# A change to a kernel

A Trainium2 kernel in raw Bass. Each change is traced through the code before it is run; then its result is given, and at the end why.

## The inputs

From the reference program:

~~~python
D_MODEL = 2048
BATCH = 1
SEQ = 256
DEPTH = 1
CHUNK = 64
EPS = 1e-6
NEG_INF = -1e30
D_MIX = D_MODEL
DIFF_WIDTH = D_MIX // 2
GMLP_WIDTH = D_MIX - DIFF_WIDTH
DIFF_HEADS = 8
DIFF_QK_DIM = DIFF_WIDTH // DIFF_HEADS // 2
DIFF_V_DIM = 2 * DIFF_QK_DIM
ROPE_DIMS = DIFF_QK_DIM // 4
ROPE_THETA = 500000.0
Q_BLOCK = 128
GMLP_GROUPS = 8
GMLP_GROUP_CH = GMLP_WIDTH // GMLP_GROUPS
GMLP_LEN = 128
Q_COLS = DIFF_HEADS * 2 * DIFF_QK_DIM
K_COLS = DIFF_HEADS * 2 * DIFF_QK_DIM
V_COLS = DIFF_HEADS * DIFF_V_DIM
U_COLS = GMLP_WIDTH
Z_COLS = GMLP_WIDTH
IN_COLS = Q_COLS + K_COLS + V_COLS + U_COLS + Z_COLS
PEER_HEADS = 8
PEER_N_KEYS = 128
PEER_N_EXPERTS = PEER_N_KEYS * PEER_N_KEYS
PEER_QUERY_DIM = 256
PEER_HALF = PEER_QUERY_DIM // 2
PEER_TOPK = 16
PEER_TOKEN_BLOCK = 128
kernel_name = "hymba_diffattn_gmlp_peer_block"
_drawn_inputs = setup_inputs
def setup_inputs(seed: int = 0) -> dict:
    key = jax.random.key(seed)
    ks = jax.random.split(key, 20)
    f32 = jnp.float32
    nrm = lambda k, shape, s: jax.random.normal(k, shape, f32) * s
    gain = lambda k, shape: 1.0 + 0.02 * jax.random.normal(k, shape, f32)
    return {
        "x": jax.random.normal(ks[0], (BATCH, SEQ, D_MODEL), f32),
        "mix_norm_g": gain(ks[1], (DEPTH, D_MODEL)),
        "w_in": nrm(ks[2], (DEPTH, D_MODEL, IN_COLS), D_MODEL ** -0.5),
        "lambda_q1": nrm(ks[3], (DEPTH, DIFF_QK_DIM), 0.1),
        "lambda_k1": nrm(ks[4], (DEPTH, DIFF_QK_DIM), 0.1),
        "lambda_q2": nrm(ks[5], (DEPTH, DIFF_QK_DIM), 0.1),
        "lambda_k2": nrm(ks[6], (DEPTH, DIFF_QK_DIM), 0.1),
        "subln_g": gain(ks[7], (DEPTH, DIFF_V_DIM)),
        "gmlp_z_norm_g": gain(ks[8], (DEPTH, GMLP_WIDTH)),
        "gmlp_w_s": nrm(ks[9], (DEPTH, GMLP_GROUPS, GMLP_LEN, GMLP_LEN), GMLP_LEN ** -0.5),
        "gmlp_b_s": gain(ks[10], (DEPTH, GMLP_GROUPS, GMLP_LEN)),
        "gmlp_out_g": gain(ks[11], (DEPTH, GMLP_WIDTH)),
        "w_out": nrm(ks[12], (DEPTH, D_MIX, D_MODEL), D_MIX ** -0.5),
        "ffn_norm_g": gain(ks[13], (DEPTH, D_MODEL)),
        "peer_w_q": nrm(ks[14], (DEPTH, D_MODEL, PEER_HEADS * PEER_QUERY_DIM), D_MODEL ** -0.5),
        "peer_sub_keys": nrm(ks[15], (DEPTH, PEER_HEADS, 2, PEER_N_KEYS, PEER_HALF), PEER_HALF ** -0.5),
        "peer_u": nrm(ks[16], (DEPTH, PEER_N_EXPERTS, D_MODEL), D_MODEL ** -0.5),
        "peer_v": nrm(ks[17], (DEPTH, PEER_N_EXPERTS, D_MODEL), 0.3),
        "final_norm_g": gain(ks[18], (D_MODEL,)),
    }
def setup_inputs(seed=0):
    import zlib
    import numpy as np
    out = dict(_drawn_inputs(seed))
    spreads = {}
    factors = {'lambda_q1': 3.294,
     'lambda_q2': 64.0,
     'subln_g': 12.623,
     'gmlp_z_norm_g': 21.557,
     'gmlp_b_s': 18.962,
     'gmlp_out_g': 10.647,
     'ffn_norm_g': 11.407,
     'final_norm_g': 8.046}
    for name, (base, spread) in spreads.items():
        noise = np.random.default_rng([zlib.crc32(name.encode()), seed]).standard_normal(out[name].shape)
        drawn = base * np.exp(spread * noise) if base else spread * noise
        out[name] = __import__('jax').numpy.asarray(drawn.astype(out[name].dtype))
    for name, factor in factors.items():
        out[name] = (out[name] * factor).astype(out[name].dtype)
    return out
~~~

## The kernel

This version passes the check below. Parts that the changes do not touch are left out, as marked.

~~~python
import math
import numpy as np
import concourse.bass as bass
from concourse import mybir
from contextlib import ExitStack
FP32 = mybir.dt.float32
FP32R = mybir.dt.float32r
U32 = mybir.dt.uint32
ALU = mybir.AluOpType
ACT = mybir.ActivationFunctionType
AX = mybir.AxisListType
P = 128
T, D = 256, 2048
TT = T // P
KT = D // P
HALF = D // 2
BANK = 512
HEADS, QK, VD = 8, 64, 128
# ... lines 19 to 23 left out
PH, TOPK, NKEYS = 8, 16, 128
HC = 2 * PH
FLOOR = -3.0e38
NEG = -1e30
UNIT = 1024
N_PROJ, N_OUT, N_WQ = 5 * KT, 2 * KT, 2 * HC
OUT0 = N_PROJ
WQ0 = OUT0 + N_OUT
WQ_END = WQ0 + N_WQ
RAW_SLOTS, HI_SLOTS, LO_SLOTS = 4, 4, 2
# ... lines 34 to 42 stand in the diff
Q_, K_, V_, Z_, U_ = range(5)
COLS = {Z_: 4096, U_: 3072, Q_: 0, K_: 1024, V_: 2048}
ATT0 = 3 * KT
COMBOS = TT * HEADS
# ... lines 47 to 49 left out
PIECES = HC + 2 + PH + 2 * 7 + 1
PLAIN = set(range(HC)) | set(range(HC + 2, HC + 2 + PH))
# ... lines 52 to 57 left out
ROWS_SAVED_AT, ROWS_BACK_AT = 32, 35
TOKB = 4
N_BATCH = ND // TOKB
SPREAD0 = 60
SPREAD_END = SPREAD0 + N_BATCH
FIRST_WEIGHTS_AT = SPREAD_END + 2
def piece_counts():
# ... lines 65 to 67 left out
        counts[j] = n
        plain[j] = n > 0 and all((k + i) % PIECES in PLAIN for i in range(n))
        k += n
    assert k == 2 * PIECES
# ... lines 72 to 80 stand in the diff
W_PAIRS = 3
OUT_ORDER = [(0, 0), (1, 0), (0, 1), (1, 1), (2, 0), (3, 0), (2, 1), (3, 1)]
def by_pool(n):
    return n < N_U and n % 2 == 1 and PLAIN_STEP.get((n - 5) // 2, False)
LOW_COUNT = {n: sum(by_pool(i) == by_pool(n) for i in range(n + 1)) for n in range(N_U)}
LOW_COUNT |= {n: LOW_COUNT[N_U - 2] + 1 + (n - N_U) // 2 + 1 for n in range(N_U, N_U + N_V)}
assert not by_pool(N_U - 2) and not by_pool(N_U - 1)
def gated(j):
    return min(ND, max(0, TOKB * (j + 1 - SPREAD0)))
def hybrid_peer_block(nc, x, w_in, w_out, wq_t, keys_t, u_t, peer_u, peer_v, ws_t, bs_t, gain_t, ffn_gain, z_gain,
                      final_gain, lambdas, rope, out):
    ctx = ExitStack()
    with ctx:
        base = (nc.sbuf_base + 63) // 64 * 64
        def at(name, off, shape, dt=FP32):
            return nc.alloc_sbuf_tensor_at(name, shape, dt, offset=base + off)
        def sem(name):
            return ctx.enter_context(nc.semaphore(name))
        KB = 1024
        store = at("store", 0, [P, NKEYS, ND])
        X = at("X", 0, [P, TT, D])
        GRP = at("GRP", 16 * KB, [P, 5, TT, HALF])
        MIX = at("MIX", 56 * KB, [P, TT, D])
        QT = at("QT", 72 * KB, [P, HEADS, T])
        KTr = at("KTr", 80 * KB, [P, HEADS, T])
        PR = at("PR", 88 * KB, [P, 2, 2, T])
        AM = at("AM", 92 * KB, [P, 2, T])
        AT = at("AT", 94 * KB, [P, 2, P])
# ... lines 109 to 112 left out
        SQX = at("SQX", 88 * KB, [P, TT, D])
        ZG = at("ZG", 184 * KB, [P, HALF])
        WST = at("WST", 192 * KB, [P, GROUPS, P])
# ... lines 116 to 118 left out
        QTQ = at("QTQ", 60 * KB, [P, HC, T])
        CAND = at("CAND", 60 * KB, [P, PH, TOPK, TOPK])
        EQ = at("EQ", 68 * KB, [P, PH, TOPK, TOPK])
        S16 = at("S16", 84 * KB, [P, TT, HC, TOPK])
        I16 = at("I16", 86 * KB, [P, TT, HC, TOPK], U32)
        I16F = at("I16F", 88 * KB, [P, TT, HC, TOPK])
        BEST = at("BEST", 90 * KB, [P, PH, TOPK])
        CI = at("CI", 90 * KB + 512, [P, PH, TOPK], U32)
# ... lines 127 to 139 stand in the diff
        FJ = at("FJ", 8 * KB, [P, HALF])
        OUTB = at("OUTB", 12 * KB, [P, DT, T])
        RAW = at("RAW", 144 * KB, [P, RAW_SLOTS, UNIT])
        LO = at("LO", 160 * KB, [P, LO_SLOTS, UNIT], FP32R)
        RING_RAW = at("RING_RAW", 144 * KB, [P, RING, UNIT])
        RING_LO = at("RING_LO", 144 * KB, [P, RING, UNIT], FP32R)
        V_RAW = at("V_RAW", 128 * KB, [P, V_RING, UNIT])
# ... lines 147 to 161 stand in the diff
        W1 = at("W1", XT0, [P, 2, 2, ND], FP32R)
        W2 = at("W2", XT0 + 16 * ND, [P, 2, 2, ND], FP32R)
        WHL = [W0, W1, W2]
        IDENT = small("IDENT", [P, P])
        IOTA = small("IOTA", [P, NKEYS])
# ... lines 167 to 173 stand in the diff
        LS = small("LS", [P, 2, 2])
        RL = small("RL", [P, 2, 2])
        GM = small("GM", [P, 3, PH])
        TMP = small("TMP", [P, ND])
        DOTS = small("DOTS", [P, 2, NG])
# ... lines 179 to 185 stand in the diff
        x_ready, small_ready = [sem(f"x_ready{i}") for i in range(2)], sem("small_ready")
        late_ready, sq_ready, inv_ready, xs_last = sem("late_ready"), sem("sq_ready"), sem("inv_ready"), sem("xs_last")
        gain_ready, row_scales = sem("gain_ready"), sem("row_scales")
# ... lines 189 to 208 left out
        keys_ready = sem("keys_ready")
# ... lines 210 to 213 left out
        v_ready = [sem(f"v_ready{i}") for i in range(V_RING)]
        top_ready, low_dve, low_pool = sem("top_ready"), sem("low_dve"), sem("low_pool")
        top_used, low_used = sem("top_used"), sem("low_used")
# ... lines 217 to 225 stand in the diff
        out_tr, out_added = sem("out_tr"), sem("out_added")
        scaled, act_scaled, gained = sem("scaled"), sem("act_scaled"), sem("gained")
        fg_ready, fin, stored = sem("fg_ready"), sem("fin"), sem("stored")
        v_view = peer_v.rearrange("(e j) d -> e j d", j=NKEYS)
        def raw_of(n):
            return RING_RAW[:, n % RING, :] if n < N_U else V_RAW[:, V_PLACE[(n - N_U) % V_RING], :]
        def low_of(n):
            return RING_LO[:, n % RING, :] if n < N_U else V_LO[:, V_PLACE[(n - N_U) % V_RING], :]
# ... lines 234 to 237 left out
        def landing(n):
            return ring_ready[n % RING] if n < N_U else v_ready[(n - N_U) % V_RING]
# ... lines 240 to 243 left out
        def _(sp):
# ... lines 245 to 248 left out
            sp.dma_start(X[:, 1, 0:HALF], x[P:T, 0:HALF]).then_inc(x_ready[0], 16)
            for n in range(KT):
                if n == 2:
                    for tt in range(TT):
                        sp.dma_start(X[:, tt, HALF:D], x[tt * P:(tt + 1) * P, HALF:D]).then_inc(x_ready[1], 16)
# ... lines 254 to 270 left out
            for n in range(N_U + N_V):
# ... lines 272 to 275 left out
                elif n < RING:
                    sp.wait_ge(used, WQ_END - RING + n + 1)
                elif v < RING:
                    sp.wait_ge(low_used, n - RING + 1)
                elif v < V_RING:
                    sp.wait_ge(low_used, N_U)
                else:
                    sp.wait_ge(low_used, n - V_RING + 1)
                if n < N_U:
                    j, half = divmod(n, 2)
                    src = u_t[j, :, half * UNIT:(half + 1) * UNIT]
                else:
                    half, j = divmod(v, NKEYS)
# ... lines 289 to 292 left out
            for tt, cols, done, count in stores:
                sp.wait_ge(done, count)
                sp.dma_start(out[tt * P:(tt + 1) * P, cols], X1R[:, tt, cols]).then_inc(stored, 16)
            sp.wait_ge(stored, 16 * len(stores))
        @block.gpsimd
        def _(pool):
            nc.gpsimd.memset(IDENT[:], 0.0).then_inc(consts, 1)
# ... lines 300 to 305 left out
            pool.wait_ge(used, 4)
            pool.dma_start(ROPE[:], rope).then_inc(small_ready, 16)
            pool.dma_start(LAMV[:].rearrange("p a b -> p (a b)"), lambdas.broadcast_to([P, 4 * QK])).then_inc(small_ready, 16)
            pool.wait_ge(used, 10)
            pool.dma_start(WST[:], ws_t).then_inc(late_ready, 16)
            pool.dma_start(BS[:], bs_t).then_inc(late_ready, 16)
            pool.wait_ge(used, 16)
            pool.dma_start(ZG[:], z_gain.broadcast_to([P, HALF])).then_inc(late_ready, 16)
# ... lines 314 to 317 left out
            for n in range(BESIDE0 + 1, BESIDE1, 2):
                pool.wait_ge(hi_ready, n + 1)
                pool.wait_ge(used, n - (LO_SLOTS - 1))
                nc.gpsimd.tensor_tensor(LO[:, n % 2, :], RAW[:, n % 4, :], HI[:, n % 4, :].bitcast(FP32),
                                        ALU.subtract).then_inc(lo_ready[n % 2], 1)
            pool.wait_ge(x1_ready, 8)
            for tt in range(TT):
                pool.dma_start(x1_dram[tt * P:(tt + 1) * P, :], X[:, tt, :]).then_inc(x1_saved, 16)
# ... lines 326 to 346 stand in the diff
                    .then_inc(low_pool, 1)
# ... lines 348 to 358 stand in the diff
                    low(2 * j + 5)
                if j == ROWS_SAVED_AT:
                    pool.wait_ge(spk, 1)
# ... lines 362 to 381 stand in the diff
            assert not late
            pool.wait_ge(fg_ready, 16 * D // BANK)
            for tt in range(TT):
                pool.wait_ge(sums, 6 + tt + 1)
                nc.gpsimd.tensor_tensor(X1R[:, tt, 0:HALF], X1R[:, tt, 0:HALF], FG[:, 0:HALF], ALU.mult).then_inc(gained, 1)
        @block.scalar
        def _(act):
            def hi_part(slot):
                nc.scalar.activation(HI[:, slot, :], RAW[:, slot, :], ACT.Copy).then_inc(hi_ready, 1)
            def hi(n):
                act.wait_ge(raw_ready[n % 4], 16 * (n // RAW_SLOTS + 1))
                if n >= HI_SLOTS:
                    act.wait_ge(used, n - (HI_SLOTS - 1))
                hi_part(n % 4)
            def hi_at(it, per, u):
                act.wait_ge(raw_ready[u % 4], it * (4 * per) + 16 * (u // 4 + 1))
                act.wait_ge(used, it * per + (u - (HI_SLOTS - 1)))
# ... lines 399 to 405 left out
            def root(count, dst):
                act.wait_ge(means, count)
                nc.scalar.activation(dst, dst, ACT.Sqrt).then_inc(roots, 1)
            def transposed_hi(kp, bank, count, gain):
                act.wait_ge(tr_done, count)
                for k in (2 * kp, 2 * kp + 1):
                    src = PS[:, bank, (k % 2) * T:(k % 2 + 1) * T]
                    ins = nc.scalar.activation(xT[:, k, 0, :], src, ACT.Copy, scale=GT[:, gain, k:k + 1])
                ins.then_inc(tr_hi, 1)
            act.dma_start(X[:, 0, 0:HALF], x[0:P, 0:HALF]).then_inc(x_ready[0], 16)
            act.wait_ge(consts, 3)
            nc.scalar.activation(SS[:, 4:5], IDENT[:, 0:1], ACT.Copy).then_inc(warm, 1)
# ... lines 418 to 425 left out
            def copy_out(g):
                act.wait_ge(row_scales, 1)
                for tt in range(TT):
                    for c in range(2):
                        act.wait_ge(used, KT * (g + 1))
# ... lines 431 to 433 left out
            def heads_out(b):
                act.wait_ge(qk_tr, b + 1)
                nc.scalar.activation((QT, KTr)[b // 4][:, 2 * (b % 4):2 * (b % 4) + 2, :],
                                     PS[:, b, :].rearrange("p (a b) -> p a b", a=2), ACT.Copy).then_inc(qk_out, 1)
            def exps(c):
# ... lines 439 to 442 left out
                for m in range(2):
                    ins = nc.scalar.activation(PR[:, c % 2, m, 0:keys], PS[:, m, 0:keys], ACT.Exp,
# ... lines 445 to 523 left out
            nc.scalar.activation(XS[:, 1, HALF:D], X[:, 1, HALF:D], ACT.Copy, scale=SS[:, 9:10]).then_inc(xs_last, 1)
# ... lines 525 to 531 left out
            def top(n):
                act.wait_ge(landing(n), 16 * landings(n))
                if n < HI_SLOTS:
                    act.wait_ge(used, WQ_END - HI_SLOTS + n + 1)
# ... lines 536 to 538 left out
                nc.scalar.activation(HI[:, n % HI_SLOTS, :], raw_of(n), ACT.Copy).then_inc(top_ready, 1)
            def gelu(j):
                act.wait_ge(summed, j + 1)
# ... lines 542 to 545 left out
                if t < ND:
                    nc.scalar.activation(store[:, j, t:ND], TMP[:, t:ND], ACT.Gelu_apprx_tanh)
                nc.scalar.activation(TMP[:, 0:t], TMP[:, 0:t], ACT.Gelu_apprx_tanh).then_inc(gelus, 1)
            def first_scores_out(o):
                tt = TILE_ORDER[o]
                for b in range(4):
                    act.wait_ge(sc_done, 4 * o + b + 1)
                    nc.scalar.activation(SC[:, tt, 4 * b:4 * b + 4, :],
                                         PS[:, 4 + b, :].rearrange("p (a b) -> p a b", b=NKEYS), ACT.Copy).then_inc(sc_out, 1)
            def picks_to_rows(o):
                tt = TILE_ORDER[o]
                act.wait_ge(picks_tr, o + 1)
                rows = S0 if tt else P
                nc.scalar.activation(EG[:, :, tt * P:tt * P + rows],
                                     PS[:, 7 - o, 0:3 * P].rearrange("p (a b) -> p a b", b=P)[:, :, 0:rows], ACT.Copy)                    .then_inc(picks_out, 1)
            def low_half_out(j):
# ... lines 562 to 568 stand in the diff
            def put_gates(b):
                if b == 0:
                    act.wait_ge(spk_saved, 16)
                act.wait_ge(g_mul, b + 1)
                j0, t0 = SPREAD0 + b, b * TOKB
                nc.scalar.activation(store[:, j0:NKEYS, t0:t0 + TOKB],
                                     PS[:, G_BANK + b % 2, 0:TOKB * NKEYS].rearrange("p (t j) -> p j t", t=TOKB)[:, j0:NKEYS, :],
                                     ACT.Copy).then_inc(g_put, 1)
            def weights_hi(q):
                j = 2 * q % NKEYS
                if q >= W_PAIRS:
                    act.wait_ge(low_used, N_U + 2 * (q - W_PAIRS) + 2)
                if 2 * q < NKEYS:
                    act.wait_ge(g_mul, N_BATCH)
                    act.wait_ge(g_done, N_BATCH)
                    if j + 1 >= SPREAD0:
                        act.wait_ge(landed, j + 1 - SPREAD0 + 1)
                if q == 1:
                    act.wait_ge(low_used, N_U - 1)
                nc.scalar.activation(WHL[q % W_PAIRS][:, :, 0, :], store[:, j:j + 2, :], ACT.Copy).then_inc(w_hi, 1)
# ... lines 589 to 609 left out
            for v in range(N_V):
# ... lines 611 to 614 left out
                if v == LAST_DOT:
                    act.wait_ge(dots, 1)
                    nc.scalar.activation(DOTS[:, 0, :], DOTS[:, 0, :], ACT.Gelu_apprx_tanh).then_inc(dots_gelu, 1)
            nc.scalar.activation(GM[:, 2, 0:1], GM[:, 1, 0:1], ACT.Sqrt).then_inc(warm, 1)
            for i in range(DT):
                act.wait_ge(flushed, DT + i + 1)
# ... lines 621 to 641 left out
        def _(dve):
# ... lines 643 to 664 left out
            def transposed_lo(kp, bank, count, gain):
                dve.wait_ge(tr_hi, count)
                for k in (2 * kp, 2 * kp + 1):
                    src = PS[:, bank, (k % 2) * T:(k % 2 + 1) * T]
                    hi_part = xT[:, k, 0, :].bitcast(FP32)
                    ins = v.scalar_tensor_tensor(xT[:, k, 1, :], src, GT[:, gain, k:k + 1], hi_part,
# ... lines 671 to 692 left out
            def rotate(g, tt):
                rows = GRP[:, g, tt, :].rearrange("p (b d) -> p b d", d=QK)
# ... lines 695 to 803 left out
            def residual(g, b):
                tt, c = divmod(b, 2)
                cols = slice(g * UNIT + c * BANK, g * UNIT + (c + 1) * BANK)
# ... lines 807 to 817 left out
            def row_scale(tt, halves):
# ... lines 819 to 821 left out
                for half in range(halves):
                    cols = slice(half * HALF, (half + 1) * HALF)
# ... lines 824 to 861 left out
            def choice(o):
# ... lines 863 to 900 left out
                v.tensor_tensor(gates, gates, GM[:, 1, :].unsqueeze(2).broadcast_to([P, PH, TOPK]), ALU.mult).then_inc(picks, 1)
                if not o:
# ... lines 903 to 906 left out
                    v.tensor_copy(SPK[:, 2, :].bitcast(FP32), ROWS[:, 2]).then_inc(spk, 1)
# ... lines 908 to 915 left out
            def low_pair(v):
                if v >= N_V:
                    return
                n = N_U + v
# ... lines 920 to 928 left out
            def sum_halves(j):
                dve.wait_ge(low_used, 2 * j + 2)
                dve.wait_ge(copied, j + 1)
# ... lines 932 to 939 stand in the diff
                dve.wait_ge(g_done, b)
                v.tensor_tensor(ONE1[:], IOTA[:].unsqueeze(1).broadcast_to([P, TOKB, NKEYS]),
                                EG[:, 0, b * TOKB:(b + 1) * TOKB].unsqueeze(2).broadcast_to([P, TOKB, NKEYS]), ALU.is_equal)
                for i in range(TOKB):
                    t = b * TOKB + i
                    ins = v.tensor_scalar(ONE2[:, 4 * i:4 * i + 4, :], IOTA[:].rearrange("p (q c) -> p q c", q=4),
                                          EG[:, 1, t:t + 1], EG[:, 2, t:t + 1], ALU.is_equal, ALU.mult)
                ins.then_inc(ones, 1)
            def apply_gates(b):
                dve.wait_ge(g_done, b + 1)
                j0, t0 = SPREAD0 + b, b * TOKB
                dve.wait_ge(gelus, j0)
                part = store[:, 0:j0, t0:t0 + TOKB]
                v.tensor_tensor(part, part, PS[:, G_BANK + b % 2, 0:TOKB * NKEYS]
                                .rearrange("p (t j) -> p j t", t=TOKB)[:, 0:j0, :], ALU.mult).then_inc(g_mul, 1)
            def land(j):
                dve.wait_ge(gelus, j + 1)
                dve.wait_ge(g_put, min(N_BATCH, j + 1 - SPREAD0))
                t = gated(j)
                v.tensor_tensor(store[:, j, 0:t], store[:, j, 0:t], TMP[:, 0:t], ALU.mult).then_inc(landed, 1)
            def half_rows(k):
# ... lines 961 to 978 stand in the diff
                j, pair = 2 * q % NKEYS, WHL[q % W_PAIRS]
                v.tensor_tensor(pair[:, :, 1, :], store[:, j:j + 2, :], pair[:, :, 0, :].bitcast(FP32),
                                ALU.subtract).then_inc(w_lo, 1)
# ... lines 982 to 984 left out
            for j in range(NKEYS):
# ... lines 986 to 1003 left out
                if j in HALF_STEPS:
                    half_rows(HALF_STEPS.index(j))
                if j == FIRST_WEIGHTS_AT:
                    weights_lo(0)
            def flush(half, i, dst):
                dve.wait_ge(half_done, DT * half + i + 1)
                v.tensor_reduce(dst[:, i, 0:ND], PS[:, V_BANKS[i], 0:2 * ND].rearrange("p (a t) -> p t a", a=2), AX.X, ALU.add)\
                    .then_inc(flushed, 1)
            for u in range(N_V):
# ... lines 1013 to 1015 left out
                    low_pair(u + 4)
                if u == NKEYS - 1:
                    for i in range(DT):
# ... lines 1019 to 1026 stand in the diff
                        dve.wait_ge(dots_gelu, 1)
                        link(v.tensor_tensor(DOTS[:, 0, :], DOTS[:, 0, :], PK4[:, 2, :].bitcast(FP32), ALU.mult))
                    half_rows(k)
                    if k == 2 * NG - 1:
                        dve.wait_ge(halves, 2 * NG)
                        v.tensor_tensor(DOTS[:, 0, :], DOTS[:, 0, :], DOTS[:, 1, :], ALU.add).then_inc(dots, 1)
            for i in range(DT):
                flush(1, i, OUTB)
            dve.wait_ge(x1_back, 16 * TT * D // BANK)
            def add_out(c, tt, count):
                dve.wait_ge(out_tr, count)
                cols = slice(c * BANK, (c + 1) * BANK)
                v.tensor_tensor(X1R[:, tt, cols], PS[:, V_BANKS[count - 1], :], X1R[:, tt, cols], ALU.add)\
# ... lines 1040 to 1042 left out
            dve.wait_ge(fg_ready, 16 * D // BANK)
# ... lines 1044 to 1050 left out
            def final_scale(tt, cols):
                dve.wait_ge(scaled, tt + 1)
                v.scalar_tensor_tensor(X1R[:, tt, cols], X1R[:, tt, cols], SS[:, 8 + tt:9 + tt], FG[:, cols],
                                       ALU.mult, ALU.mult).then_inc(fin, 1)
# ... lines 1055 to 1062 left out
        def _(pe):
            mm = nc.tensor.matmul
            def transpose_tiles(src, tiles, bank, tt):
                for k in tiles:
                    b = bank + (k - tiles[0]) // 2
                    last = nc.tensor.transpose(PS[:, b, (k % 2) * T + tt * P:(k % 2) * T + (tt + 1) * P],
                                               src[:, tt, k * P:(k + 1) * P], IDENT[:])
                    if tt == TT - 1 and k % 2:
                        last.then_inc(tr_done, 1)
            def row_unit(u, bank, high, low, first, last, low_ready, free=None):
                h, l = HI[:, u % 4, :], LO[:, u % 2, :]
                halves = [slice(c * BANK, (c + 1) * BANK) for c in range(2)]
                for tt in range(TT):
# ... lines 1076 to 1083 left out
                    for c in range(2):
                        ins = mm(banks[c], low(tt), h[:, halves[c]], start=False, stop=last and tt > 0)
# ... lines 1086 to 1090 left out
            def column_unit(u, bank, low_ready, ready=None):
                def tile(kk):
                    return (KT // 2) * (u % 2) + kk, slice(kk * P, (kk + 1) * P)
                def high_part(kk):
                    k, cols = tile(kk)
# ... lines 1096 to 1102 left out
                for kk in range(8):
                    k, cols = tile(kk)
# ... lines 1105 to 1121 left out
            def heads_transposed(b):
                g = (Q_, K_)[b // 4]
                pe.wait_ge(roped, 2 * g + 2)
                for h in (2 * (b % 4), 2 * (b % 4) + 1):
                    for tt in range(TT):
                        last = nc.tensor.transpose(PS[:, b, (h % 2) * T + tt * P:(h % 2) * T + (tt + 1) * P],
                                                   GRP[:, g, tt, h * P:(h + 1) * P], IDENT[:])
                last.then_inc(qk_tr, 1)
            def scores(c):
# ... lines 1131 to 1134 left out
                for m in range(2):
                    half = slice(QK * m, QK * (m + 1))
                    last = mm(PS[:, m, 0:keys], QT[half, h, tt * P:(tt + 1) * P], KTr[half, h, 0:keys],
                              start=True, stop=True)
                last.then_inc(scored, 1)
            def probs_transposed(c):
# ... lines 1141 to 1143 left out
                for kt in range(c // HEADS + 1):
                    last = nc.tensor.transpose(PS[:, 2, kt * P:(kt + 1) * P], AM[:, c % 2, kt * P:(kt + 1) * P], IDENT[:])
                last.then_inc(at_done, 1)
            def times_values(c):
# ... lines 1148 to 1151 left out
                for kt in range(tt + 1):
                    last = mm(PS[:, 3, 0:VD], AT[:, kt, :], GRP[:, V_, kt, h * VD:(h + 1) * VD],
# ... lines 1154 to 1196 left out
            def mix_positions():
                pe.wait_ge(consts, 4)
                pe.wait_ge(evac, 20)
                for tt in range(TT):
                    pe.wait_ge(z_ready, tt + 1)
                    for g in range(GROUPS):
                        last = mm(PS[:, 4 + 2 * tt + g // 4, (g % 4) * P:(g % 4 + 1) * P], WST[:, g, :],
# ... lines 1204 to 1227 left out
            for tt in range(TT):
                for k, n in ((KT - 2, WQ0 - 2), (KT - 1, WQ0 - 1)):
                    for c in range(2):
                        dst, cols = PS[:, 4 + 2 * tt + c, :], slice(c * BANK, (c + 1) * BANK)
                        mm(dst, x_part(k, 0)(tt), HI[:, n % 4, cols], start=False, stop=False)
                        mm(dst, x_part(k, 0)(tt), LO[:, n % 2, cols], start=False, stop=False)
                        ins = mm(dst, x_part(k, 1)(tt), HI[:, n % 4, cols], start=False, stop=k == KT - 1)
# ... lines 1235 to 1255 left out
            def spread(b):
# ... lines 1257 to 1259 left out
                for t in range(TOKB):
                    last = mm(PS[:, G_BANK + b % 2, t * NKEYS:(t + 1) * NKEYS].rearrange("p (q c) -> p q c", q=4),
# ... lines 1262 to 1264 left out
            def picks_transposed(o):
                pe.wait_ge(picks, o + 1)
                for r in range(3):
                    last = nc.tensor.transpose(PS[:, 7 - o, r * P:(r + 1) * P], ROWS[:, r, :], IDENT[:])
                last.then_inc(picks_tr, 1)
            def key_scores(o):
                tt = TILE_ORDER[o]
                if not o:
                    pe.wait_ge(tile_out, HC)
                    pe.wait_ge(keys_ready, 16 * 4)
                for b in range(4):
                    if o:
                        pe.wait_ge(sc_out, b + 1)
                    for c in range(4 * b, 4 * b + 4):
                        last = mm(PS[:, 4 + b, (c % 4) * NKEYS:(c % 4 + 1) * NKEYS], QTQ[:, c, tt * P:(tt + 1) * P],
                                  KEYS[:, c, :], start=True, stop=True)
                    last.then_inc(sc_done, 1)
            def low_wait(n):
                pe.wait_ge(low_pool if by_pool(n) else low_dve, LOW_COUNT[n])
            def score_high(n, kk):
                j, half = divmod(n, 2)
# ... lines 1286 to 1288 left out
            def score_low(n, kk):
                j, half = divmod(n, 2)
# ... lines 1291 to 1293 left out
            for n in range(N_U):
                j = n // 2
                pe.wait_ge(top_ready, n + 1)
                if n % 2 == 0:
                    if j < 2:
                        pe.wait_ge(tile_out, HC - 1 + j)
                    elif j >= S_BANKS:
                        pe.wait_ge(summed, j - S_BANKS + 1)
                for kk in range(DT):
                    ins = score_high(n, kk)
                ins.then_inc(top_used, 1)
                if n:
                    low_wait(n - 1)
                    for kk in range(DT):
                        ins = score_low(n - 1, kk)
                    ins.then_inc(low_used, 1)
# ... lines 1310 to 1314 left out
                if n % 2 and 0 <= j - 1 - SPREAD0 < N_BATCH:
                    spread(j - 1 - SPREAD0)
            low_wait(N_U - 1)
            for kk in range(DT):
                ins = score_low(N_U - 1, kk)
            ins.then_inc(low_used, 1)
            def value_high(v, i):
                return mm(PS[:, V_BANKS[i], 0:2 * ND].rearrange("p (a t) -> p a t", a=2),
                          HI[:, v % HI_SLOTS, i * P:(i + 1) * P], weights_of(v),
                          start=v % NKEYS == 0, stop=False)
# ... lines 1325 to 1330 stand in the diff
            for v in range(N_V):
                half, j = divmod(v, NKEYS)
                pe.wait_ge(top_ready, N_U + v + 1)
                if v % 2 == 0:
                    pe.wait_ge(w_lo, v // 2 + 1)
                for i in range(DT):
                    if v == 0 and V_BANKS[i] < S_BANKS:
                        pe.wait_ge(summed, NKEYS - S_BANKS + 1 + (V_BANKS[i] - NKEYS) % S_BANKS)
                    if v == NKEYS:
                        pe.wait_ge(flushed, i + 1)
                    ins = value_high(v, i)
                ins.then_inc(top_used, 1)
                if j:
                    low_wait(N_U + v - 1)
# ... lines 1345 to 1362 stand in the diff
            for g, (c, tt) in enumerate(OUT_ORDER):
                src, i0 = (OUTA, 4 * c) if c < 2 else (OUTB, 4 * c - DT)
                pe.wait_ge(rows_out, max(g + 1, i0 + 4))
                for i in range(4):
                    last = nc.tensor.transpose(PS[:, V_BANKS[g], i * P:(i + 1) * P], src[:, i0 + i, tt * P:(tt + 1) * P],
                                               IDENT[:])
                last.then_inc(out_tr, 1)
def kernel(**inputs):
# ... lines 1371 to 1374 left out
    ang = np.arange(T, dtype=np.float32)[:, None] * inv[None, :]
# ... lines 1376 to 1403 left out
~~~

## The check

Each version is built for the chip and then run in the instruction-level simulator with its race detector on. The run must end, and the outputs must be finite and agree with the reference within bounds. A version can fail by a data race, a semaphore race, a deadlock, NaN or inf, wrong values, a read of memory that it has not written, or a refusal by the build. The simulator fills memory that was never written with NaN and refuses most reads of bytes that still belong to an earlier tile.

## Change 1, to the kernel above

~~~diff
--- before.py
+++ after.py
@@ -34,9 +34,14 @@
 RING = 6
 V_RING = 10
 V_PLACE = [8, 9, 4, 5, 6, 7, 0, 1, 2, 3]
-NS, ND = 32, 224
-SLOTS, NG = 4, 32
-assert SLOTS * NS == P
+NA, NB_ = 32, 16
+NS = NA + NB_
+ND = T - NS
+GROUPS_A, GROUPS_B = P * NA // P, P * NB_ // P
+NG = GROUPS_A + GROUPS_B
+PICKS = PH * TOPK
+ROW_SLOTS = 3
+TMP_ROWS = 8
 S0 = ND - P
 N_U, N_V = 2 * NKEYS, 2 * NKEYS
 DT = HALF // P
@@ -72,9 +77,14 @@
     return counts, plain
 PIECE_COUNT, PLAIN_STEP = piece_counts()
 HALVES = 4 * NG
-HALF_STEPS = list(range(SPREAD0 + 2, SPREAD_END, 4)) + list(range(SPREAD_END, NKEYS - 2))
-HALF_UNITS = [1 + i * 248 // (HALVES - len(HALF_STEPS)) for i in range(HALVES - len(HALF_STEPS))]
+HALF_STEPS = list(range(40, SPREAD0, 3)) + list(range(SPREAD0, SPREAD_END, 2)) + list(range(SPREAD_END, NKEYS - 3))
+HALF_UNITS = [6 + i * 243 // (HALVES - len(HALF_STEPS)) for i in range(HALVES - len(HALF_STEPS))]
 LAST_DOT = HALF_UNITS[2 * NG - 1 - len(HALF_STEPS)]
+FIRST_B_DOT = HALF_UNITS[2 * GROUPS_A - len(HALF_STEPS)]
+FIRST_B_SUM = HALF_UNITS[2 * NG + 2 * GROUPS_A - len(HALF_STEPS)]
+SEL_A_AT = 2 * NKEYS - 4
+assert 0 < FIRST_B_DOT and LAST_DOT < NKEYS - 1 and FIRST_B_SUM >= NKEYS + 62
+GATHERED = {j: (ROW_SLOTS if j >= ROWS_BACK_AT else 0) + sum(i < j for i in HALF_STEPS) for j in range(NKEYS)}
 S_BANKS = 3
 G_BANK = 3
 V_BANKS = (5, 6, 7, 3, 4, 2, 0, 1)
@@ -127,13 +137,13 @@
         CIA = at("CIA", 91 * KB, [P, PH, TOPK], U32)
         CF = at("CF", 91 * KB + 512, [P, PH, TOPK])
         ROWS = at("ROWS", 92 * KB, [P, 3, PH * TOPK])
-        SPK = at("SPK", 94 * KB, [P, 3, SLOTS * NG], U32)
+        SPK = at("SPK", 94 * KB, [P, 3, PICKS], U32)
         KEYS = at("KEYS", 96 * KB, [P, HC, NKEYS])
         XT0 = 112 * KB
         xT = at("xT", XT0, [P, KT, 2, T], FP32R)
         HOLES = at("HOLES", XT0, [P, 2 * KT, T])[:, :, ND:T]
-        ONE2 = HOLES[:, 16:32, :]
-        TMPL = HOLES[:, 8:8 + ND // 32, :]
+        ONE2 = HOLES[:, 16:32, 0:32]
+        TMPL = HOLES[:, 16 - TMP_ROWS:16, 0:ND // TMP_ROWS]
         OUTA = at("OUTA", XT0 + 8 * KB, [P, DT, T])
         X1R = at("X1R", 20 * KB, [P, TT, D])
         FG = at("FG", 0, [P, D])
@@ -147,15 +157,20 @@
         V_LO = at("V_LO", 128 * KB, [P, V_RING, UNIT], FP32R)
         HI = at("HI", 168 * KB, [P, HI_SLOTS, UNIT], FP32R)
         X4 = at("X4", 184 * KB, [P, D])
+        X8 = at("X8", XT0 + 8 * KB, [P, D])
         ACC4 = at("ACC4", 184 * KB, [P, D])
-        PICKED = at("PICKED", 192 * KB, [P, D])
+        ACC8 = at("ACC8", 40 * KB, [P, D])
+        FGAIN = at("FGAIN", 192 * KB, [P, D])
+        PICKED = [at("PICKED0", 192 * KB, [P, HALF]), at("PICKED1", 196 * KB, [P, HALF]), at("PICKED2", 104 * KB, [P, HALF])]
+        PK4 = at("PK4", 108 * KB, [P, 3, NG], U32)
         off = [200 * KB]
         def small(name, shape, dt=FP32):
             n = 4 * int(np.prod(shape[1:]))
             t = at(name, off[0], shape, dt)
             off[0] += (n + 31) // 32 * 32
             return t
-        SEL = at("SEL", off[0] + 16 * ND, [P, NS])
+        SEL4 = at("SEL4", off[0] + 16 * ND, [P, NA])
+        SEL8 = at("SEL8", off[0] + 16 * ND + 4 * NA, [P, NB_])
         W0 = at("W0", off[0], [P, 2, 2, ND], FP32R)
         EG = small("EG", [P, 3, ND])
         ONE1 = small("ONE1", [P, TOKB, NKEYS])
@@ -167,7 +182,6 @@
         GT = small("GT", [P, 3, KT])
         BS = small("BS", [P, GROUPS])
         SS = small("SS", [P, 12])
-        PK4 = at("PK4", off[0], [P, 3, NG], U32)
         GS = small("GS", [P, 2, 3, TT, GROUPS])
         LAM = small("LAM", [P, 8])
         NB = small("NB", [P, 2, 2])
@@ -179,7 +193,8 @@
         PS = ctx.enter_context(nc.psum_tensor("PS", [P, 8, BANK], FP32))
         x1_dram = nc.dram_tensor("x1_spill", [T, D], FP32).ap()
         xs_dram = nc.dram_tensor("xs_spill", [NS, D], FP32).ap()
-        spk_dram = nc.dram_tensor("spk_spill", [NS, 3, SLOTS * NG], U32).ap()
+        xg_dram = nc.dram_tensor("xg_spill", [NS, D], FP32).ap()
+        spk_dram = nc.dram_tensor("spk_spill", [NS, 3, PICKS], U32).ap()
         raw_ready = [sem(f"raw_ready{i}") for i in range(RAW_SLOTS)]
         hi_ready, used = sem("hi_ready"), sem("used")
         lo_ready = [sem(f"lo_ready{i}") for i in range(LO_SLOTS)]
@@ -217,9 +232,10 @@
         summed, gelus, landed = sem("summed"), sem("gelus"), sem("landed")
         copied = sem("copied")
         ones, g_done, g_mul, g_put = sem("ones"), sem("g_done"), sem("g_mul"), sem("g_put")
-        xs_saved, x4_ready, x4_scaled = sem("xs_saved"), sem("x4_ready"), sem("x4_scaled")
+        xs_saved, fgain_ready, xs_back = sem("xs_saved"), sem("fgain_ready"), sem("xs_back")
+        x4_scaled, xg_saved, x4_ready, x8_ready = sem("x4_scaled"), sem("xg_saved"), sem("x4_ready"), sem("x8_ready")
         spk, spk_saved, spk_back = sem("spk"), sem("spk_saved"), sem("spk_back")
-        row_ready = [sem(f"row_ready{i}") for i in range(2)]
+        row_ready = [sem(f"row_ready{i}") for i in range(ROW_SLOTS)]
         halves, dots, dots_gelu, sel_ready = sem("halves"), sem("dots"), sem("dots_gelu"), sem("sel_ready")
         w_hi, w_lo, half_done, flushed = sem("w_hi"), sem("w_lo"), sem("half_done"), sem("flushed")
         rows_out = sem("rows_out")
@@ -326,21 +342,27 @@
             pool.wait_ge(rows_ready, 5)
             pool.wait_ge(xs_last, 1)
             pool.dma_start(xs_dram, XS[S0:P, TT - 1, :]).then_inc(xs_saved, 16)
-            pool.wait_ge(used, WQ0 + 4)
+            pool.wait_ge(used, WQ0 + 2)
             for half in range(2):
                 cols = slice(half * HALF, (half + 1) * HALF)
-                pool.dma_start(PICKED[:, cols], ffn_gain[:, cols].broadcast_to([P, HALF])).then_inc(x4_ready, 16)
+                pool.dma_start(FGAIN[:, cols], ffn_gain[:, cols].broadcast_to([P, HALF])).then_inc(fgain_ready, 16)
             pool.wait_ge(xs_saved, 16)
-            for s in range(SLOTS):
-                pool.wait_ge(used, WQ0 + 8 + 2 * s)
-                pool.dma_start(X4[s * NS:(s + 1) * NS, :], xs_dram).then_inc(x4_ready, 16)
-            for q in range(4):
-                pool.wait_ge(used, WQ0 + 16 + 2 * q)
-                pool.dma_start(KEYS[:, 4 * q:4 * q + 4, :], keys_t[:, 4 * q:4 * q + 4, :]).then_inc(keys_ready, 16)
-            pool.wait_ge(x4_ready, 16 * (SLOTS + 2))
+            pool.wait_ge(used, WQ0 + 6)
+            pool.dma_start(X4[0:NS, :], xs_dram).then_inc(xs_back, 16)
+            pool.wait_ge(fgain_ready, 16 * 2)
+            pool.wait_ge(xs_back, 16)
             for half in range(2):
                 cols = slice(half * HALF, (half + 1) * HALF)
-                nc.gpsimd.tensor_tensor(X4[:, cols], X4[:, cols], PICKED[:, cols], ALU.mult).then_inc(x4_scaled, 1)
+                nc.gpsimd.tensor_tensor(X4[0:NS, cols], X4[0:NS, cols], FGAIN[0:NS, cols], ALU.mult).then_inc(x4_scaled, 1)
+            pool.wait_ge(x4_scaled, 2)
+            pool.dma_start(xg_dram, X4[0:NS, :]).then_inc(xg_saved, 16)
+            for q in range(4):
+                pool.wait_ge(used, WQ0 + 14 + 2 * q)
+                pool.dma_start(KEYS[:, 4 * q:4 * q + 4, :], keys_t[:, 4 * q:4 * q + 4, :]).then_inc(keys_ready, 16)
+            pool.wait_ge(xg_saved, 16)
+            for r in range(P // NA):
+                pool.wait_ge(used, WQ0 + 22 + 2 * r)
+                pool.dma_start(X4[r * NA:(r + 1) * NA, :], xg_dram[0:NA, :]).then_inc(x4_ready, 16)
             def low(n):
                 pool.wait_ge(top_ready, n + 1)
                 nc.gpsimd.tensor_tensor(low_of(n), raw_of(n), HI[:, n % HI_SLOTS, :].bitcast(FP32), ALU.subtract)\
@@ -348,11 +370,12 @@
             def gather(k):
                 table = peer_u if k < 2 * NG else peer_v
                 g, half = k % (2 * NG) // 2, k % 2
-                if k >= 2:
-                    pool.wait_ge(halves, k - 1)
-                pool.indirect_dma_start(PICKED[:, half * HALF:(half + 1) * HALF], None,
+                if k >= ROW_SLOTS:
+                    pool.wait_ge(halves, k - ROW_SLOTS + 1)
+                pool.indirect_dma_start(PICKED[k % ROW_SLOTS][:], None,
                                         table.rearrange("e (a c) -> (e a) c", a=2),
-                                        bass.IndirectOffsetOnAxis(PK4[:, half, g:g + 1], 0)).then_inc(row_ready[half], 16)
+                                        bass.IndirectOffsetOnAxis(PK4[:, half, g:g + 1], 0))\
+                    .then_inc(row_ready[k % ROW_SLOTS], 16)
             for j in range(NKEYS):
                 if by_pool(2 * j + 5):
                     pool.wait_ge(low_dve, LOW_COUNT[2 * j + 4])
@@ -362,20 +385,27 @@
                     pool.dma_start(spk_dram, SPK[S0:P, :, :]).then_inc(spk_saved, 16)
                 if j == ROWS_BACK_AT:
                     pool.wait_ge(spk_saved, 16)
-                    for s in range(SLOTS):
-                        pool.dma_start(PK4[s * NS:(s + 1) * NS, :, :], spk_dram[:, :, s * NG:(s + 1) * NG])\
-                            .then_inc(spk_back, 16)
-            pool.wait_ge(spk_back, 16 * SLOTS)
-            pool.wait_ge(x4_scaled, 2)
-            for k in range(len(HALF_STEPS) + 2):
+                    for r in range(P // NA):
+                        pool.dma_start(PK4[r * NA:(r + 1) * NA, :, 0:GROUPS_A],
+                                       spk_dram[0:NA, :, r * GROUPS_A:(r + 1) * GROUPS_A]).then_inc(spk_back, 16)
+                    for r in range(P // NB_):
+                        pool.dma_start(PK4[r * NB_:(r + 1) * NB_, :, GROUPS_A:NG],
+                                       spk_dram[NA:NS, :, r * GROUPS_B:(r + 1) * GROUPS_B]).then_inc(spk_back, 16)
+                    pool.wait_ge(spk_back, 16 * (P // NA + P // NB_))
+                for k in range(GATHERED.get(j - 1, 0), GATHERED.get(j, 0)):
+                    gather(k)
+            for k in range(GATHERED[NKEYS - 1], len(HALF_STEPS) + ROW_SLOTS):
                 gather(k)
+            pool.wait_ge(low_used, N_U)
+            for r in range(P // NB_):
+                pool.dma_start(X8[r * NB_:(r + 1) * NB_, :], xg_dram[NA:NS, :]).then_inc(x8_ready, 16)
             late = [(X1R[:, tt, c * BANK:(c + 1) * BANK], x1_dram[tt * P:(tt + 1) * P, c * BANK:(c + 1) * BANK], x1_back)
                     for tt in range(TT) for c in range(D // BANK)]
             late += [(FG[:, c * BANK:(c + 1) * BANK], final_gain[:, c * BANK:(c + 1) * BANK].broadcast_to([P, BANK]), fg_ready)
                      for c in range(D // BANK)]
-            for k in range(len(HALF_STEPS) + 2, HALVES):
+            for k in range(len(HALF_STEPS) + ROW_SLOTS, HALVES):
                 gather(k)
-                if HALF_UNITS[k - 2 - len(HALF_STEPS)] >= NKEYS + 50 and late:
+                if HALF_UNITS[k - ROW_SLOTS - len(HALF_STEPS)] >= NKEYS + 50 and late:
                     pool.wait_ge(low_used, N_U + NKEYS + 44)
                     dst, src, done = late.pop(0)
                     pool.dma_start(dst, src).then_inc(done, 16)
@@ -562,7 +592,7 @@
                 act.wait_ge(low_used, 2 * j + 2)
                 if j:
                     act.wait_ge(summed, j)
-                nc.scalar.activation(TMPL, PS[:, j % S_BANKS, ND:2 * ND].rearrange("p (q c) -> p q c", c=32), ACT.Copy).then_inc(copied, 1)
+                nc.scalar.activation(TMPL, PS[:, j % S_BANKS, ND:2 * ND].rearrange("p (q c) -> p q c", q=TMP_ROWS), ACT.Copy).then_inc(copied, 1)
             def gates_exp(o):
                 act.wait_ge(best_ready, o + 1)
                 nc.scalar.activation(ROWS[:, 2, :], ROWS[:, 2, :], ACT.Exp).then_inc(gexp, 1)
@@ -932,8 +962,8 @@
                 if j > SPREAD0:
                     dve.wait_ge(landed, j - SPREAD0)
                 dst = store[:, j, :] if j < SPREAD0 else TMP[:]
-                v.tensor_tensor(dst.rearrange("p (q c) -> p q c", c=32),
-                                PS[:, j % S_BANKS, 0:ND].rearrange("p (q c) -> p q c", c=32), TMPL, ALU.add).then_inc(summed, 1)
+                v.tensor_tensor(dst.rearrange("p (q c) -> p q c", q=TMP_ROWS),
+                                PS[:, j % S_BANKS, 0:ND].rearrange("p (q c) -> p q c", q=TMP_ROWS), TMPL, ALU.add).then_inc(summed, 1)
             def one_hots(b):
                 if b == 0:
                     dve.wait_ge(picks_out, TT)
@@ -961,18 +991,23 @@
                 half = k % 2
                 g = k % (2 * NG) // 2
                 cols = slice(half * HALF, (half + 1) * HALF)
-                dve.wait_ge(row_ready[half], 16 * (k // 2 + 1))
+                rows = PICKED[k % ROW_SLOTS][:]
+                dve.wait_ge(row_ready[k % ROW_SLOTS], 16 * (k // ROW_SLOTS + 1))
                 if k < 2 * NG:
                     if k == 0:
-                        dve.wait_ge(x4_scaled, 2)
-                    ins = v.tensor_tensor_reduce(PICKED[:, cols], PICKED[:, cols], X4[:, cols], 1.0, 0.0, ALU.mult, ALU.add,
+                        dve.wait_ge(x4_ready, 16 * (P // NA))
+                    if k == 2 * GROUPS_A:
+                        dve.wait_ge(x8_ready, 16 * (P // NB_))
+                    x_rows = X4 if g < GROUPS_A else X8
+                    ins = v.tensor_tensor_reduce(rows, rows, x_rows[:, cols], 1.0, 0.0, ALU.mult, ALU.add,
                                                  DOTS[:, half, g:g + 1])
-                elif g == 0:
-                    ins = v.tensor_scalar(ACC4[:, cols], PICKED[:, cols], DOTS[:, 0, g:g + 1], None, ALU.mult)
                 else:
-                    dve.wait_ge(halves, k - 1)
-                    ins = v.scalar_tensor_tensor(ACC4[:, cols], PICKED[:, cols], DOTS[:, 0, g:g + 1], ACC4[:, cols],
-                                                 ALU.mult, ALU.add)
+                    acc = (ACC4 if g < GROUPS_A else ACC8)[:, cols]
+                    if g in (0, GROUPS_A):
+                        ins = v.tensor_scalar(acc, rows, DOTS[:, 0, g:g + 1], None, ALU.mult)
+                    else:
+                        dve.wait_ge(halves, k - 1)
+                        ins = v.scalar_tensor_tensor(acc, rows, DOTS[:, 0, g:g + 1], acc, ALU.mult, ALU.add)
                 ins.then_inc(halves, 1)
             def weights_lo(q):
                 dve.wait_ge(w_hi, q + 1)
@@ -1019,8 +1054,9 @@
                         flush(0, i, OUTA)
                 if u == 0:
                     dve.wait_ge(ones, N_BATCH)
-                    v.tensor_reduce(SEL[:], IDENT[:].rearrange("p (s t) -> p t s", s=SLOTS), AX.X, ALU.add)\
-                        .then_inc(sel_ready, 1)
+                    for sel, n in ((SEL4, NA), (SEL8, NB_)):
+                        v.tensor_reduce(sel[:], IDENT[:].rearrange("p (s t) -> p t s", t=n), AX.X, ALU.add)\
+                            .then_inc(sel_ready, 1)
                 if u in HALF_UNITS:
                     k = len(HALF_STEPS) + HALF_UNITS.index(u)
                     if k == 2 * NG:
@@ -1325,6 +1361,12 @@
             def value_low(v, i):
                 return mm(PS[:, V_BANKS[i], 0:ND], low_of(N_U + v)[:, i * P:(i + 1) * P],
                           weights_of(v)[:, 0, :], start=False, stop=v % NKEYS == NKEYS - 1)
+            def gathered_out(i, acc, sel, at0, n):
+                for h in range(2):
+                    d = (1 - h) * DT + i
+                    c = 2 * ND + h * NS + at0
+                    ins = mm(PS[:, V_BANKS[i], c:c + n], acc[:, d * P:(d + 1) * P], sel[:], start=False, stop=True)
+                return ins
             pe.wait_ge(picks_out, TT)
             pe.wait_ge(g_mul, N_BATCH)
             pe.wait_ge(g_put, N_BATCH)
@@ -1345,18 +1387,19 @@
                     for i in range(DT):
                         ins = value_low(v - 1, i)
                     ins.then_inc(low_used, 1)
+                if v == SEL_A_AT:
+                    pe.wait_ge(sel_ready, 2)
+                    pe.wait_ge(halves, HALVES - 2 * GROUPS_B)
+                    for i in range(DT):
+                        gathered_out(i, ACC4, SEL4, 0, NA)
                 if j == NKEYS - 1:
                     low_wait(N_U + v)
                     for i in range(DT):
                         ins = value_low(v, i)
                         if half:
                             if i == 0:
-                                pe.wait_ge(sel_ready, 1)
                                 pe.wait_ge(halves, HALVES)
-                            for h in range(2):
-                                d = (1 - h) * DT + i
-                                ins = mm(PS[:, V_BANKS[i], 2 * ND + h * NS:2 * ND + (h + 1) * NS],
-                                         ACC4[:, d * P:(d + 1) * P], SEL[:], start=True, stop=True)
+                            ins = gathered_out(i, ACC8, SEL8, NA, NB_)
                         ins.then_inc(half_done, 1)
                     pe.wait_ge(half_done, DT * (half + 1))
                     pe.sem_inc(low_used, 1)
~~~

### Trace

1. Hunks in order.
   - Constants: NA=32, NB_=16, NS=48, ND=208; GROUPS_A=32, GROUPS_B=16, NG=48; three row slots; TMP_ROWS=8.
   - Schedules: HALVES=192, new HALF_STEPS and HALF_UNITS, FIRST_B_DOT, FIRST_B_SUM, SEL_A_AT=252, GATHERED.
   - SBUF: ONE2 and TMPL recut; X8 added at XT0+8 KB, ACC8 at 40 KB, FGAIN at 192 KB; PICKED becomes three 4 KB buffers; PK4 moves to 108 KB; SEL becomes SEL4 and SEL8.
   - DRAM `xg_spill`; semaphores `fgain_ready`, `xs_back`, `xg_saved`, `x8_ready`, and a third `row_ready`.
   - Pool: gain applied to 48 rows, spilled and reloaded four times; gathers interleaved with the scoring loop; X8 loaded after `low_used` reaches N_U.
   - Scalar and vector: TMPL copy and `sum_halves` use q=8; `half_rows` chooses X4 or X8, ACC4 or ACC8.
   - Tensor: `gathered_out` with `start=False`, the A part at v=252, the B part at the end.

2. Schedules. HALF_STEPS has 7 entries (40 to 58), 26 (60 to 110) and 13 (112 to 124), 46 in all, as N_BATCH=52 and SPREAD_END=112. HALF_UNITS has 146 entries from 6 to 6+241=247, all distinct. LAST_DOT is entry 49, which is 87; FIRST_B_DOT is entry 18, which is 35; FIRST_B_SUM is entry 114, which is 195. The asserts hold (87 < 127, 195 >= 190).

3. Row slots. `gather(k)` waits `halves >= k - 2`. Slot k%3 was last read by half k-3, whose increment makes `halves` k-2, so the slot is free. `row_ready[k % 3]` holds one transfer in flight and the wait is 16*(k//3+1). First trips: k=0,1,2 at pool step 35; k=3 at step 41 after half 0 at vector step 40. GATHERED[127]=49, so the following `range(49, 49)` is empty. Slots close.

4. PK4. Four DMAs fill columns 0:32 and eight fill 32:48, on partitions 0:128 each. `pool.wait_ge(spk_back, 16 * (P // NA + P // NB_))` is 192, the total, before any gather. Store is now 128*208*4 = 106496 bytes = 104 KB, so PICKED2 (104 to 108 KB) and PK4 (108 KB, 576 bytes) sit beyond it, below XT0 at 112 KB. What lines 109-118 placed there is left out.

5. X4 route. FGAIN arrives (32), xs rows arrive (16), two multiplies on partitions 0:48 raise `x4_scaled` to 2, which the pool awaits before writing `xg_dram`; `xg_saved` is awaited before X4 is overwritten by four copies. The vector engine waits for `x4_ready` 64 at k=0. All three orders use full completion counts. The last `used` wait is WQ0+28, within 32 units.

6. PSUM. Columns are 416 + h*48 + at0, ending at 512, exactly the bank. Does `start=False` read stale data? The Trainium skill's PSUM page says a first_mm matmul clears the written bits of the whole bank for its quadrants and a later matmul without it overwrites where bits are clear. `start=v % NKEYS == 0` at v=128 clears the bank, and the value matmuls write only 0:416. So at v=252 the A columns are overwritten once, and the B columns (at0=32) once. Closed for the written bits.

7. A sum. A-sum halves end at k=159, so `halves` 160 = 192-32 covers them, at unit 194. The vector loop's last half is at unit 247, so neither wait on PE waits for vector work placed after it. SEL4 and SEL8 give 2 increments, matched by `sel_ready` 2. SEL rearranges IDENT with t=32 and t=16, giving [P,32] and [P,16]. Closed for these waits, counts and shapes.

8. ACC8 covers 40 to 48 KB, that is store rows 49 to 59. In the second pass those rows are needed up to v=187; the first ACC8 write is at unit 195, after `weights_lo` of that pair on the same engine, which waits `w_hi`, and behind a `row_ready` wait whose gather had waited for a `halves` count raised after it. X1R ends at 36 KB, now in row 44; the pool waits `low_used` 428, which is reached in step v=172 after `w_lo` 87, and pair 86 holds rows 44 and 45. Closed.

9. X8 and what else lives at XT0+8 KB. X8 is 120 to 128 KB (8 KB per partition, all partitions). OUTA shares those bytes but is first written at u=127, after LAST_DOT=87 and behind `flush`'s wait on `half_done`, which PE raises after its `w_lo` waits, so that overlap closes.

10. Does TMPL also lie there? `HOLES = at("HOLES", XT0, [P, 2 * KT, T])[:, :, ND:T]` has rows of 1 KB; `TMPL = HOLES[:, 16 - TMP_ROWS:16, 0:ND // TMP_ROWS]` is rows 8 to 15, columns 208 to 233. In bytes that is XT0 + 8 KB + i*1 KB + 832 to 936, i = 0..7. Every one of those runs is inside X8.

11. Who uses TMPL last? The scalar engine's copy for j does `act.wait_ge(low_used, 2 * j + 2)`, then writes TMPL and raises `copied`. `sum_halves(j)` waits `low_used` 2j+2 and `copied` j+1, then reads TMPL and raises `summed`. For a middle trip j=60, both follow `low_used` 122, far below 256, with PE's bank reuse waiting on `summed`. For j=127 both wait for 256, the same value that releases the pool's X8 DMAs.

12. Does some other pool wait order them? Before `pool.wait_ge(low_used, N_U)`, the last gather (k=48) waits `halves >= 46`, raised by the vector engine at step 124. Its printed waits on `spk_back`, `top_ready` and `low_dve` tell nothing about `copied` 128 or `summed` 128. The pool waits on neither semaphore before `pool.dma_start(X8[r * NB_:(r + 1) * NB_, :], ...)`. In the other direction, neither the TMPL copy nor the read for j=127 waits on `x8_ready`; that wait stands at k=64, unit 35.
    Any wait in the left-out part of `sum_halves` concerns the vector engine and cannot hold the pool back.

13. So after `low_used` reaches 256 three accesses start freely: the DMA writing X8, the scalar write of TMPL, and the vector read of TMPL. The Trainium skill's overview says that engines run in parallel and synchronise only through semaphores, so neither copy nor sum is ordered against the DMA. If the DMA lands first, the scalar copy damages gathered x rows for tokens 240 to 255; if it lands between copy and read, scores of key row 127 are wrong. On every schedule the pair is unordered.

14. Remaining places. ONE2 `[:, 16:32, 0:32]` is at XT0+16 KB and above, outside X8. W1 and W2 end at XT0+6656 bytes, below X8. SEL4 and SEL8 end 3520 bytes past W0's base, within the EG/ONE1 area of 4544 bytes, and are written after `ones` 52 and after the first weights, which waited `g_done`. No further fault in these places.

15. Weighing: the counts, PSUM bits and slots close. One unordered overlap remains, X8's DMA against TMPL's last write and read for j=127. It holds on every schedule, and a race detector reports it before any output comparison. The forecast is a data race.

Verdict before the run: it fails with a data race (chance of passing: 4 in 100).

### Result

The version failed with a data race.

~~~text
RaceCondition: Single-core race (core 0)
WRITE(X8_96) without proper synchronization with prior op READ(HOLES_82) which is DVE instruction #1509, but this WRITE is only synchronized with DVE instructions through #1507. The current op is SDMA packets on SWDGE queue 0 (qPoolDynamic) engines 0,1,2,3,4,5,6,7,8,9,10,11,12,13,14,15 (#83 on engine 0).
Prior Instruction I-9639 : DVE TensorTensor wait:S[landed]>=66 out=[dt.float32@TMP_122_set:[[208, 128], [1, 208]]] in=[dt.float32@PS_set:[[4096, 128], [1, 208]], dt.float32@HOLES_82_set+2256:[[8192, 128], [256, 8], [1, 26]]] op=AluOpType.add  update:S[summed]++1
Current Instruction I-1937 :  PL DMACopy wait:S[low_used]>=256 out=[dt.float32@X8_96_set:[[2048, 16], [1, 2048]]] in=[dt.float32@xg_spill_set+65536:[[2048, 16], [1, 2048]]] queue=qPoolDynamic mode=Copy oob_is_err=True cce_op=AluOpType.bypass single_packet=False ant_dge_precooked=False  update:S[x8_ready]+=16
~~~

## Why change 1 failed

Another version passed the same check. Against the failing version:

~~~diff
--- before.py
+++ after.py
@@ -397,6 +397,7 @@
             for k in range(GATHERED[NKEYS - 1], len(HALF_STEPS) + ROW_SLOTS):
                 gather(k)
             pool.wait_ge(low_used, N_U)
+            pool.wait_ge(summed, NKEYS)
             for r in range(P // NB_):
                 pool.dma_start(X8[r * NB_:(r + 1) * NB_, :], xg_dram[NA:NS, :]).then_inc(x8_ready, 16)
             late = [(X1R[:, tt, c * BANK:(c + 1) * BANK], x1_dram[tt * P:(tt + 1) * P, c * BANK:(c + 1) * BANK], x1_back)
@@ -1361,11 +1362,11 @@
             def value_low(v, i):
                 return mm(PS[:, V_BANKS[i], 0:ND], low_of(N_U + v)[:, i * P:(i + 1) * P],
                           weights_of(v)[:, 0, :], start=False, stop=v % NKEYS == NKEYS - 1)
-            def gathered_out(i, acc, sel, at0, n):
+            def gathered_out(i, acc, sel, at0, n, last):
                 for h in range(2):
                     d = (1 - h) * DT + i
                     c = 2 * ND + h * NS + at0
-                    ins = mm(PS[:, V_BANKS[i], c:c + n], acc[:, d * P:(d + 1) * P], sel[:], start=False, stop=True)
+                    ins = mm(PS[:, V_BANKS[i], c:c + n], acc[:, d * P:(d + 1) * P], sel[:], start=last, stop=last)
                 return ins
             pe.wait_ge(picks_out, TT)
             pe.wait_ge(g_mul, N_BATCH)
@@ -1391,7 +1392,7 @@
                     pe.wait_ge(sel_ready, 2)
                     pe.wait_ge(halves, HALVES - 2 * GROUPS_B)
                     for i in range(DT):
-                        gathered_out(i, ACC4, SEL4, 0, NA)
+                        gathered_out(i, ACC4, SEL4, 0, NA, False)
                 if j == NKEYS - 1:
                     low_wait(N_U + v)
                     for i in range(DT):
@@ -1399,7 +1400,7 @@
                         if half:
                             if i == 0:
                                 pe.wait_ge(halves, HALVES)
-                            ins = gathered_out(i, ACC8, SEL8, NA, NB_)
+                            ins = gathered_out(i, ACC8, SEL8, NA, NB_, True)
                         ins.then_inc(half_done, 1)
                     pe.wait_ge(half_done, DT * (half + 1))
                     pe.sem_inc(low_used, 1)
~~~

The rule is from the Trainium skill's overview: engines run in parallel and synchronise only through semaphores; the message reports the DMA's write without proper synchronization with the vector read. `X8` takes XT0+8 KB to XT0+16 KB. `TMPL` is rows 8 to 15 of `HOLES`, columns 208 to 233, so all of it lies inside `X8`. In the message, offset 2256 = 8*256 + 208 with `[256, 8], [1, 26]` is `TMPL`, read by I-9639 in `sum_halves`. Its `S[landed]>=66` is `j - SPREAD0` for j=126.

The pool's DMA I-1937 waits only on `low_used` 256. That increment follows PE's bank wait `summed` 125 (j=127, three banks) and its `low_dve` wait for the vector engine's `low(255)` of step j=125, and neither implies the sum of j=126, which raises `summed` to 127. The detector finds DVE ordered only through #1507, while the read is #1509. The pair of j=127, whose copy and sum both wait for `low_used` 256 and then for each other's counts, is open too.

The added `pool.wait_ge(summed, NKEYS)` orders both: the vector engine raises 128 only after the sum of j=127, which itself waited `copied` 128 and so covers the scalar write. This is a cure. A chip could be harmed: the DMA may land before the read of j=126, or around the copy and read of j=127.

In the first kernel nothing printed loads these bytes by DMA so early; `OUTA` is first written at u=127 by the vector engine itself.

The trace in hindsight. The forecast was right. Steps 10 to 13 decided it: `TMPL` inside `X8`, and no pool wait on `copied` or `summed`.

Step 15 is too narrow: "X8's DMA against TMPL's last write and read for j=127". The reported read is that of j=126 (`landed` 66 = 126 - 60); step 11 skipped that trip, although PE's last bank wait is only `summed` 125.

Step 8's order, "after `weights_lo` of that pair on the same engine", rested on left-out lines of the vector loop. Step 4 left open what the omitted allocations place at 104 to 112 KB. The passing version keeps those layouts, so in the simulator both doubts close. No second fault was named. The passing version also changes `start` and `stop` in `gathered_out`; the message names no PSUM access and the failing version was stopped by the race, so these runs neither confirm nor refute step 6's "Closed" for the flags as first written.

To carry over. When a new DMA destination reuses bytes of an old buffer, list every strided view carved from that region and check that the DMA waits for the last reader of each, including readers on another engine that run after the semaphore it waits on.
